# A change to a kernel

A Trainium2 kernel in Tile. Each change is traced through the code before it is run; then its result is given, and at the end why.

## The inputs

From the reference program:

~~~python
D_MODEL = 1024
BATCH = 1
SEQ = 512
DEPTH = 1
GRID_W = 64
CTX_LEN = 256
D_MIX = D_MODEL
HG_WIDTH = D_MIX // 2
HG_HEAD_DIM = 128
HG_HEADS = HG_WIDTH // HG_HEAD_DIM
ML_WIDTH = D_MIX - HG_WIDTH
ML_HEADS = 4
ML_V_DIM = ML_WIDTH // ML_HEADS
ML_QK_DIM = ML_V_DIM // 2
ML_QK_WIDTH = ML_HEADS * ML_QK_DIM
N_ML_GATES = 4 * ML_HEADS
IN_SIZES = (HG_WIDTH, HG_WIDTH, HG_WIDTH, HG_WIDTH, HG_WIDTH, ML_QK_WIDTH, ML_QK_WIDTH, ML_WIDTH, ML_WIDTH, N_ML_GATES)
D_IN = 5 * HG_WIDTH + 2 * ML_QK_WIDTH + 2 * ML_WIDTH + N_ML_GATES
CONV_K = 3
D_FF = 2816
CHUNK = 64
N_MOD = 9
EPS = 1e-6
kernel_name = 'hybrid_hgrn2_mlstm_macaron_dit_layer'
_first_inputs = setup_inputs
_narrow_inputs = setup_inputs
~~~

The reference program's inputs, by name, type and shape:

~~~text
x: float32 [1, 512, 1024]
c: float32 [1, 1024]
ctx: float32 [1, 256, 1024]
c_ctx: float32 [1024]
w_mod: float32 [1, 1024, 9216]
b_mod: float32 [1, 9216]
norm1_w: float32 [1, 1024]
ffn1_w1: float32 [1, 1024, 5632]
ffn1_w2: float32 [1, 2816, 1024]
norm2_w: float32 [1, 1024]
w_in: float32 [1, 1024, 4112]
ml_gate_b: float32 [1, 16]
ml_conv_w: float32 [1, 3, 3, 512]
ml_conv_b: float32 [1, 512]
hg_lb_logits: float32 [2, 2, 512]
hg_norm_w: float32 [1, 512]
ml_norm_w: float32 [1, 512]
w_out: float32 [1, 1024, 1024]
norm3_w: float32 [1, 1024]
ffn2_w1: float32 [1, 1024, 5632]
ffn2_w2: float32 [1, 2816, 1024]
final_norm_w: float32 [1024]
~~~

## The kernel

This version passes the check below. Parts that the changes do not touch are left out, as marked.

~~~python
from contextlib import ExitStack
import concourse.bass as bass
import concourse.tile as tile
from concourse import mybir
from concourse.masks import make_identity
F32 = mybir.dt.float32
F32R = mybir.dt.float32r
AF = mybir.ActivationFunctionType
ALU = mybir.AluOpType
P = 128
DM = 1024
KT = DM // P
NC_ = 256
NL = 512
NT = NC_ + NL
DFF = 2816
NJ = DFF // P
EPS = 1e-6
NMOD = 9
CST, NCST = [], 0
for _n, _w in (("nw", 32), ("bmod", 72), ("gb", 1), ("cw", 36), ("cbias", 4), ("hgw", 4), ("mlw", 4)):
    CST.append((_n, NCST, _w))
    NCST += _w
CTX, LAT, LAT_A, LAT_B = (0, NC_), (NC_, NL), (NC_, 256), (NC_ + 256, 256)
# ... lines 25 to 32 stand in the diff
         "state3 gate4 fin3 gate3").split()
W_MK, W_MQ, W_MV, W_I, W_FF, W_FB, W_Q, W_G, W_O, W_N = 0, 2, 4, 8, 12, 16, 20, 24, 28, 32
class Engine:
    def __init__(self, builder, engine):
        self.builder, self.engine = builder, engine
    def __getattr__(self, name):
        f = getattr(self.engine, name)
        if not callable(f):
            return f
        def issue(*a, **kw):
            r = f(*a, **kw)
            if self.builder.ordered:
                self.builder.tc.keep_in_program_order(r)
            return r
        return issue
class Engines:
    def __init__(self, builder, nc):
        self.sync = nc.sync
        for n in ("tensor", "vector", "scalar", "gpsimd"):
            setattr(self, n, Engine(builder, getattr(nc, n)))
class Space1:
    def __init__(self, builder, pool):
        self.b, self.pool = builder, pool
        self.x = pool.tile([P, KT + 1, NT], F32, name="x")
    def tile(self, shape, dt, name=None, bufs=None):
        return self.pool.tile(shape, dt, name="six", bufs=8)
    half_tile = lambda self, shape: self.tile(shape, F32R)
    quad = lambda self, dt: self.pool.tile([P, DM], dt, name="four", bufs=5)
    pair = lambda self: self.pool.tile([P, DM], F32R, name="two", bufs=2)
    wide = lambda self: self.b.modp.tile([P, NT], F32, name="wm", bufs=2)
    sums = lambda self, j: [self.quad(F32) for _ in range(2)]
    rows = lambda self, j, i: self.x[:, 2 * ((j + 2) % 4) + i, :]
    up = lambda self, j: self.rows(j, 0).rearrange("p (h t) -> p h t", h=2)
    gate = lambda self, j: self.rows(j, 1)
    def last(self):
        t = self.pair()
        return t[:, :DM // 2], t[:, DM // 2:]
    def operands(self):
        ts = {i: [self.half_tile([P, 4, 384]) for _ in range(2)] for i in (1, 0, 2, 3)}
        self.T = [lambda q, t=ts[i]: tuple(x[:, q, :] for x in t) for i in range(4)]
        return [[ts[i]] for i in range(4)]
class Builder:
    ordered = False
    def __init__(self, tc, T, out):
        self.tc, self.T, self.out = tc, T, out
        self.nc = Engines(self, tc.nc)
    def split(self, hi, lo, src):
        nc = self.nc
        nc.scalar.activation(hi, src, AF.Copy)
        nc.vector.tensor_tensor(out=lo, in0=src, in1=hi.bitcast(F32), op=ALU.subtract)
# ... lines 83 to 91 stand in the diff
        nc.scalar.activation(sq, x, AF.Square)
        if lane not in S:
            S[lane] = sq
            return lambda: None
        eng = nc.gpsimd if lane == "p" else nc.vector
        return lambda: eng.tensor_tensor(out=S[lane], in0=S[lane], in1=sq, op=ALU.add)
    def rms_sum(self, accs, n):
        nc, nt = self.nc, n // P
        pss = self.aux.tile([P, 512], F32, name="aux")
        for i, acc in enumerate(accs):
            for t in range(nt):
                nc.tensor.matmul(pss[:, t:t + 1], lhsT=acc[:, t * P:(t + 1) * P], rhs=self.ones[:, 0:1],
                                 start=(i == 0 and t == 0), stop=(i == len(accs) - 1 and t == nt - 1))
        ms = self.small.tile([P, 8], F32, name="hms")[:, :nt]
        self.ts(ms, pss[:, :nt], 1.0 / DM, ALU.mult, EPS, ALU.add)
        return ms
    def rms_diag(self, ms):
        nt = ms.shape[1]
        r = self.small.tile([P, 8], F32, name="hr")[:, :nt]
        self.nc.gpsimd.tensor_tensor(out=r, in0=ms, in1=self.mhalf[:, :nt], op=ALU.pow)
        dg = self.wide("nm_x" if nt > 2 else "dg", nt * P)
        self.tt(dg.rearrange("p (t s) -> p t s", s=P), self.ident.rearrange("p (o s) -> p o s", o=1).broadcast_to([P, nt, P]),
                r.rearrange("p (t o) -> p t o", o=1).broadcast_to([P, nt, P]), ALU.mult)
        return dg
    def wide(self, name, n):
        return self.tmp.tile([P, 512 if name != "dg" else 256], F32, name=name, bufs=1 if name == "dg" else 2)[:, :n]
    def rms_spread(self, dg):
        R = self.aux.tile([P, 512], F32, name="aux")
        self.nc.tensor.matmul(R[:, :dg.shape[1]], lhsT=self.ones, rhs=dg, start=True, stop=True)
        return R
    def rpow(self, ss, n, f):
        ms = self.small.tile([P, 8], F32, name="hms")
        self.ts(ms[:, :n], ss, f, ALU.mult, EPS, ALU.add)
        r = self.small.tile([P, 8], F32, name="hr")
        self.nc.gpsimd.tensor_tensor(out=r[:, :n], in0=ms[:, :n], in1=self.mhalf[:, :n], op=ALU.pow)
        return r[:, :n]
    def seg_x(self, seg, k):
        lo, n = seg
        return self.xc[k][:, lo:lo + n] if lo < NC_ else self.x[k][:, lo - NC_:lo - NC_ + n]
    def seg_norm(self, seg, i, box, keep=None):
        lo, n = seg
        m = self.mod_c if lo < NC_ else self.mod_l
        x, c = (self.xcT, lo) if lo < NC_ else (self.xT, lo - NC_)
        def pair(k):
            R = box["R"]
            pairs = lambda name: self.wide(name, 512).rearrange("p (q t) -> p q t", q=2)
            t = pairs("nm_x")
            u = pairs("nm_y") if keep is None else keep[:, k:k + 2, c:c + n]
            hi, lo_ = self.xhT[:, k:k + 2, lo:lo + n], self.xlT[:, k:k + 2, lo:lo + n]
            self.tt(t, x[:, k:k + 2, c:c + n], R[:, :n].rearrange("p (o t) -> p o t", o=1).broadcast_to([P, 2, n]),
                    ALU.mult)
            for q in range(2):
                kw = dict(scale=m[:, i + 1, k + q:k + q + 1], bias=m[:, i, k + q:k + q + 1])
                self.nc.scalar.activation(hi[:, q], t[:, q], AF.Identity, **kw)
                self.nc.scalar.activation(u[:, q], t[:, q], AF.Identity, **kw)
            self.tt(lo_, u, hi.bitcast(F32), ALU.subtract)
        return [lambda k=k: pair(k) for k in range(0, KT, 2)]
    def tick(self):
        if self.todo:
            f = self.todo.pop(0)
# ... lines 152 to 156 left out
    def after(self, seg, S, then):
        box = {}
        n = seg[1]
        def sums():
            box["ms"] = self.rms_sum(list(S.values()), n)
        def diag():
            box["dg"] = self.rms_diag(box["ms"])
        def spread():
            box["R"] = self.rms_spread(box["dg"])
        more = then(box)
        self.todo += [None, lambda: (sums(), diag()), None, None, spread, *more]
    def mm_seg(self, tiles, seg, last=0):
        lo, n = seg
        def step(k, i):
            wh, wl, bank, c = tiles[i]
            ks = slice(k * P, (k + 1) * P)
            one = i and tiles[i - 1][2] is bank
            two = i + 1 < len(tiles) and tiles[i + 1][2] is bank
            self.gemm3(bank[:, c:c + n], wh[:, ks], wl[:, ks], self.xh[k][:, lo:lo + n], self.xl[k][:, lo:lo + n],
# ... lines 176 to 183 left out
    def mod_tile(self, i, k):
        nc = self.nc
        wm = self.modp.tile([P, DM], F32, name="wm", bufs=2)
        nc.sync.dma_start(out=wm, in_=self.T["w_mod"][i * KT + k])
        for which, dst in ((0, self.mod_l), (1, self.mod_c)):
            if which and i not in CTX_MODS:
                continue
            scr = self.modp.tile([P, DM], mybir.dt.bfloat16, name="mod_scr", bufs=1)
            nc.vector.tensor_tensor_reduce(out=scr, in0=wm, in1=self.cb[:, which, :], scale=1.0, scalar=0.0,
                                           op0=ALU.mult, op1=ALU.add, accum_out=dst[:, i, k:k + 1])
    def mod_finish(self, i, norm=None):
        nc = self.nc
        for which, dst in ((0, self.mod_l), (1, self.mod_c)):
            if which and i not in CTX_MODS:
                continue
            d = dst[:, i, :]
            nc.vector.tensor_tensor(out=d, in0=d, in1=self.bmod[:, i, :], op=ALU.add)
            if i in (1, 4, 7):
                nc.vector.scalar_tensor_tensor(out=d, in0=d, scalar=1.0, in1=self.nw[:, i // 3, :],
# ... lines 203 to 205 left out
    def load_w(self, src, spare=None):
        nc = self.nc
        raw = self.wp.tile([P, DM], F32, name="wraw", bufs=2)
        hi = spare() if spare else self.wp.tile([P, DM], F32R, name="whi")
        lo = spare() if spare else self.wp.tile([P, DM], F32R, name="wlo")
        nc.sync.dma_start(out=raw, in_=src)
        self.split(hi, lo, raw)
        return hi, lo
    def gemm3(self, dst, wh, wl, xh, xl, k, nk, start=None, stop=None):
        nc = self.nc
        s = (k == 0) if start is None else start
        e = (k == nk - 1) if stop is None else stop
        nc.tensor.matmul(dst, lhsT=wh, rhs=xh, start=s, stop=False)
        nc.tensor.matmul(dst, lhsT=wh, rhs=xl, start=False, stop=False)
        nc.tensor.matmul(dst, lhsT=wl, rhs=xh, start=False, stop=e)
    def up_half(self, w1, j, W, c0, T, space):
        nc, H = self.nc, DM // 2
        half = lambda w: (w[:, :H], w[:, H:])
        pair = lambda: (self.wp.tile([P, DM], F32R, name="whi"), self.wp.tile([P, DM], F32R, name="wlo"))
        u, g = (self.wp.tile([P, DM], F32, name="wraw", bufs=2) for _ in range(2))
        for i, raw in ((0, g), (1, u)):
            nc.sync.dma_start(out=raw, in_=w1[j, i])
# ... lines 228 to 237 left out
        yield
        ws = pair()
        self.split(*ws, s21)
        yield
        bank = lambda: self.ps.tile([P, 512], F32, name="mm")[:, :W]
        b, a = bank(), bank()
        def product(bank, w, at, x, start, stop):
            for q in range(4):
                ks = slice(at + q * P, at + (q + 1) * P)
                xh, xl = x(q)
                for i, (l, r) in enumerate(((w[0], xh), (w[0], xl), (w[1], xh))):
                    nc.tensor.matmul(bank, lhsT=l[:, ks], rhs=r, start=(start and q == 0 and i == 0),
                                     stop=(stop and q == 3 and i == 2), skip_group_check=True)
        block = lambda k0, c: lambda q: tuple(t[k0 + q][:, c:c + W] for t in (self.xh, self.xl))
# ... lines 252 to 255 left out
        nc.scalar.copy(out=p1, in_=b)
        product(a, wa, H, block(4, c0), True, True)
        self.tt(p1, a, p1, ALU.add)
        yield
        wr = pair()
        self.split(*wr, s34)
        yield
        product(b, ws, 0, T2, False, True)
        nc.scalar.copy(out=u2, in_=b)
        yield
        c = bank()
        product(c, ws, H, T1, True, True)
        yield
# ... lines 269 to 271 left out
        nc.scalar.copy(out=g2, in_=b)
        self.tt(g2, c, g2, ALU.add)
        yield
        product(b, wd, 0, T4, False, True)
        nc.scalar.activation(g1, b, AF.Silu, scale=-1.0)
        nc.scalar.activation(g2, g2, AF.Silu, scale=-1.0)
# ... lines 278 to 281 left out
        yield sg
# ... lines 283 to 304 left out
    def half_operands(self, x, W, T):
        b11, b12, b21, b22 = (x[:, k:k + 4, c:c + W] for k in (0, 4) for c in (0, W))
        t1, t2, t3, t4 = b11, b22, b12, b21
        def sums():
            self.tt(t1, b11, b12, ALU.subtract)
            self.tt(t3, b22, b12, ALU.subtract)
            self.tt(t2, b22, t1, ALU.add)
            self.tt(t4, t2, b21, ALU.subtract)
            self.ts(t2, t2, -1.0, ALU.mult)
        def part(i, t):
            for q, (hi, lo) in enumerate(T[i]):
                n = 4 // len(T[i])
                self.split(hi, lo, t[:, n * q:n * q + n])
        return [sums] + [lambda i=i, t=t: part(i, t) for i, t in ((1, t2), (0, t1), (2, t3), (3, t4))]
    def down(self, parts, seg, m0, width, pool, gate, S=None, final=None, off=0):
        nc = self.nc
        lo, w = seg
        banks = [pool.tile([P, 512], F32, name="aux" if pool is self.aux else "mm") for _ in range(width)]
        for q, (h, l, ah, al) in enumerate(parts):
            for m in range(m0, m0 + width):
                ms = slice(m * P, (m + 1) * P)
                self.gemm3(banks[m - m0][:, :w], h[:, ms], l[:, ms], ah[:, lo - off:lo - off + w],
                           al[:, lo - off:lo - off + w], q, len(parts))
        for m in range(m0, m0 + width):
            x = self.seg_x(seg, m)
            self.stt(x, banks[m - m0][:, :w], gate[:, m:m + 1], x, ALU.mult, ALU.add)
            if S is not None:
                self.todo_add()
                self.todo_add = self.sq_add(S, m, x, w)
                if final is not None:
                    nc.scalar.activation(x, x, AF.Copy, scale=final[:, m:m + 1])
# ... lines 336 to 338 left out
    def down_last(self, last, segs, then, **kw):
        for i, (seg, gate) in enumerate(segs):
            S = {}
# ... lines 342 to 347 left out
    def ffn1(self, space, first, more, hook, mods, ahead, then):
        nc, T = self.nc, self.T
# ... lines 350 to 352 left out
        def mm(part, half, k, joint=False):
            ws, pss = part
# ... lines 355 to 366 left out
        ps = [(ws, [bank(self.ps, "mm"), bank(self.ps, "mm"), bank(self.aux, "aux") if q else bank(self.ps, "mm")])
# ... lines 368 to 375 left out
        self.ordered = True
        for j, p in enumerate(ps):
            act(p, j, self.tmp.tile([P, NT], F32))
        self.ordered = False
# ... lines 380 to 383 left out
        for j in (2, 3):
# ... lines 385 to 390 left out
            if j == 2:
                ws = [self.load_w(w1[3, half]) for half in range(2)]
# ... lines 393 to 399 left out
        def load_h(g, q):
            k0 = 4 * g + 2 * q
            hi, lo = (space.half_tile([P, 2, NT]) for _ in range(2))
            for i in range(2):
                raw = space.quad(F32)[:, :NT]
# ... lines 405 to 423 left out
        segs = [(seg, m[:, 2, :]) for seg, m in ((LAT_A, self.mod_l), (LAT_B, self.mod_l), (CTX, self.mod_c))]
# ... lines 425 to 442 left out
        for i, (ah, al) in enumerate(group[5]):
            hi, lo = (space.quad(F32R) for _ in range(2))
# ... lines 445 to 449 left out
    def ffn2(self, w1, w2, gate, first, then, final, fast):
# ... lines 451 to 458 left out
        def mm(part, half, k):
            ws, pss = part
# ... lines 461 to 496 left out
        parts, turns, late = [], [], {}
# ... lines 498 to 531 left out
    def fast_operands(self, pool, first=4):
        nc = self.nc
        x = pool.tile([P, KT, NL], F32, name="s")
        low = pool.tile([P, 4, 4, 256], F32R, name="tl")
# ... lines 536 to 541 left out
        return dict(x=x, make=make, t=[part(i) for i in range(4)], pool=pool, first=first)
    def ffn_load(self, w1, j, spare=None):
        ws = [self.load_w(w1[j, 0]), self.load_w(w1[j, 1], spare)]
        return ws, [self.ps.tile([P, 512], F32, name="mm") for _ in range(2)]
    def proj(self, ids, ctx, spare=None):
        nc = self.nc
        psc = self.ps.tile([P, 512], F32, name="mm") if ctx else None
        res = []
        for q, i in enumerate(ids):
            wh, wl = self.load_w(self.T["wi"][i], None if q else spare)
            pl = self.ps.tile([P, 512], F32, name="mm")
# ... lines 553 to 562 left out
        banks = [self.ps.tile([P, 2, 256], F32, name="mm") for _ in range(3)]
# ... lines 564 to 577 left out
    def proj_vg(self, i, put, put_gates):
# ... lines 579 to 581 left out
        ws = []
        for kk in range(2):
            raw = self.wp.tile([P, 4, 256], F32, name="wraw", bufs=2)
            hi, lo = (self.mp.tile([P, 4, 272], F32R, name="d6") for _ in range(2))
# ... lines 586 to 590 left out
            o = self.ps.tile([P, 512], F32, name="mm")[:, :272]
# ... lines 592 to 599 left out
    def tt(self, out, a, b, op):
        self.nc.vector.tensor_tensor(out=out, in0=a, in1=b, op=op)
    def ts(self, out, a, s1, op0, s2=None, op1=None):
        kw = {"op1": op1} if op1 is not None else {}
        self.nc.vector.tensor_scalar(out=out, in0=a, scalar1=s1, scalar2=s2, op0=op0, **kw)
    def stt(self, out, a, s, b, op0, op1):
        self.nc.vector.scalar_tensor_tensor(out=out, in0=a, scalar=s, in1=b, op0=op0, op1=op1)
# ... lines 607 to 610 left out
        (pf, pb), pc = self.proj((W_FF + h, W_FB + h), True)
# ... lines 612 to 619 left out
        (pq,), _ = self.proj((W_Q + h,), False)
# ... lines 621 to 627 left out
    def hg_scan(self, h):
# ... lines 629 to 634 left out
        pd = self.aux.tile([P, 4, P], F32, name="aux")
# ... lines 636 to 640 left out
        for lv in range(7):
            m = 1 << lv
            nb = 64 // m
            pl = self.aux.tile([P, 4, P], F32, name="aux")
# ... lines 645 to 653 left out
            S = n
# ... lines 655 to 669 left out
    def hg_state(self, h):
# ... lines 671 to 675 left out
        for g in range(3):
            steps = [(i, d) for i in (2 * g, 2 * g + 1) if i < 5 for d in (0, 1)]
            pt = self.aux.tile([P, 4, P], F32, name="aux")
# ... lines 679 to 682 left out
            pk = self.aux.tile([P, 4, P], F32, name="aux")
# ... lines 684 to 693 left out
        po = self.aux.tile([P, 4, P], F32, name="aux")
# ... lines 695 to 708 left out
    def features(self, i, x, w):
        pt = self.aux.tile([P, 4, P], F32, name="aux")
# ... lines 711 to 717 left out
        nc.scalar.copy(out=pad[:, 1:9, 1:65], in_=pl.rearrange("p (y x) -> p y x", x=64))
# ... lines 719 to 734 left out
        nc.scalar.copy(out=pad[:, 1:NC_ + 1], in_=pc)
# ... lines 736 to 745 left out
    def ml_rows(self, gates):
        nc = self.nc
        pg, pgc = (self.aux.tile([P, 4, P], F32, name="aux") for _ in range(2))
        for t in range(6):
            nc.tensor.transpose(out=(pgc if t < 2 else pg)[:, t - 2 if t > 1 else t, :], in_=gates[:, t, :],
                                identity=self.ident)
        pg, pgc = (x.rearrange("p c t -> p (c t)") for x in (pg, pgc))
        R = 36
# ... lines 754 to 761 left out
        for dst, r0 in ((i_, 0), (f_, 64)):
# ... lines 763 to 770 left out
        nc.scalar.activation(y_, y_, AF.Exp, scale=-1.0)
# ... lines 772 to 812 left out
        self.dg = self.dram.tile([2, 4, NL], F32, name="dg")
# ... lines 814 to 818 left out
    def ml_cols(self, rT, eT):
# ... lines 820 to 822 left out
        for half in range(2):
            pt = self.aux.tile([P, 4, P], F32, name="aux")
# ... lines 825 to 828 left out
        pe = self.aux.tile([P, 4, P], F32, name="aux")
        for c in range(4):
            nc.tensor.transpose(out=pe[:, c, :], in_=eT[:, (2 + c) * P:(3 + c) * P], identity=self.ident)
        nc.scalar.copy(out=self.cE, in_=pe[:, :, :36])
    def ml_values(self, p):
# ... lines 834 to 836 left out
        if p:
            def put(b, bank):
                nc.scalar.copy(out=v[:, 2 * b:2 * b + 2, :, 0:128], in_=bank.rearrange("p t (h e) -> p t h e", e=128))
# ... lines 840 to 843 left out
        def put(t, x):
            nc.scalar.copy(out=v[:, t, :, 0:128], in_=x.rearrange("p (h e) -> p h e", e=128))
        def put_gates(t, x):
            nc.scalar.copy(out=self.gates[:, t, :].rearrange("p (q o) -> p q o", o=32)[:, :, 0:4],
                           in_=x.rearrange("p (q h) -> p q h", h=4))
        self.proj_vg(W_MV, put, put_gates)
    def ml_pair(self, p):
        nc, mp = self.nc, self.mp
        mk, mq, mv = self.mk[:, p, :], self.mq[:, p, :], self.mv[p]
        IW = mp.tile([P, 2, NT], F32, name="d6")
        for q in range(2):
            src = self.di[:, 2 * p + q, :].rearrange("(o d) t -> o d t", o=1)
            nc.sync.dma_start(out=IW[64 * q:64 * q + 64], in_=src.broadcast_to([64, 2, NT]))
        W = mp.tile([P, 2, 2, 4, P], F32, name="wt", bufs=1)
        src = self.dg[:, 2 * p:2 * p + 2, :].rearrange("(o d) h t -> o d (h t)", o=1)
        nc.sync.dma_start(out=W.rearrange("p d h c t -> p d (h c t)"), in_=src.broadcast_to([P, 2, 2 * NL]))
        for d in range(2):
            w = W[:, d].rearrange("p h c t -> p (h c) t")
            self.tt(w, w, self.pen[:, d, :].rearrange("p (o t) -> p o t", o=1).broadcast_to([P, 8, P]), ALU.add)
            for h in range(2):
                for c in range(4):
                    col = 32 * d + 2 * p + h
                    nc.scalar.activation(W[:, d, h, c, :], W[:, d, h, c, :], AF.Exp, scale=-1.0,
                                         bias=self.cA[:, 2 + c, col:col + 1])
        kt = mp.tile([P, 6, P], F32, name="d6")
        for t0, n in ((0, 4), (4, 2)):
            pt = self.aux.tile([P, 4, P], F32, name="aux")
            for q in range(n):
                nc.tensor.transpose(out=pt[:, q, :], in_=mk[:, (t0 + q) * P:(t0 + q + 1) * P], identity=self.ident)
            nc.scalar.copy(out=kt[:, t0:t0 + n, :], in_=pt[:, :n, :])
        if self.qi is None:
            self.qi = mp.tile([P, 2, 2, NL], F32, name="qi", bufs=1)
# ... lines 876 to 878 left out
        for h in range(2):
            r = slice(64 * h, 64 * h + 64)
            self.tt(qi[r, h], mq[r].rearrange("p (o t) -> p o t", o=1).broadcast_to([64, 2, NL]), IW[r, :, NC_:],
                    ALU.mult)
        yield
        order = ((0, 1, 2, 3, 4), (1, 0, 5, 4, 3))
        C, prev = {}, [None, None]
        for i in range(5):
            for d in range(2):
# ... lines 888 to 892 left out
                pk = self.aux.tile([P, 512], F32, name="aux")
# ... lines 894 to 897 left out
                if i == 0:
                    nc.scalar.copy(out=Cn, in_=pk[:, 0:129])
                else:
                    t = c * P + (P - 1 if d == 0 else 0)
                    self.stt(Cn, prev[d], IW[:, d, t:t + 1], pk[:, 0:129], ALU.mult, ALU.add)
# ... lines 903 to 905 left out
        yield
        hs = mp.tile([P, 4, 2, P], F32, name="hs", bufs=1)
        ssq = self.small.tile([P, 8], F32, name="hss")
        for h in range(2):
            r = slice(64 * h, 64 * h + 64)
            pq = self.aux.tile([P, 4, P], F32, name="aux")
# ... lines 912 to 916 left out
        for c in range(4):
            cs = slice(c * P, (c + 1) * P)
            for h in range(2):
                po = self.aux.tile([P, 2, 256], F32, name="aux")
# ... lines 921 to 926 left out
                self.stt(dv, po[:, :, 128:129], -1.0, em, ALU.mult, ALU.max)
# ... lines 928 to 930 left out
                nc.scalar.activation(x, po[:, 0, 0:128], AF.Copy, scale=dn[:, 0:1])
                self.stt(x, po[:, 1, 0:128], dn[:, 1:2], x, ALU.mult, ALU.add)
                nc.scalar.activation(po[:, 0, 0:128], x, AF.Square, accum_out=ssq[:, 2 * c + h:2 * c + h + 1])
# ... lines 934 to 940 left out
    def gate(self, h):
        nc = self.nc
        (pg,), _ = self.proj(((W_G + h) if h < 4 else (W_O + h - 4),), False)
        s = self.mp.tile([P, NL], F32, name="w2", bufs=self.W2)
# ... lines 945 to 952 left out
    def merged(self, h, i):
        k, lo = (2 * (h - 4) + i, 0) if h >= 4 else (h, NC_ + 256 * i)
        return self.xh[k][:, lo:lo + 256], self.xl[k][:, lo:lo + 256]
    def mixer_start(self, ws):
        bank = lambda: self.ps.tile([P, 512], F32, name="mm")
        bl = [bank() for _ in ws]
        for seg in (LAT_A, LAT_B):
            self.mm_seg([(*w, b, seg[0] - NC_) for w, b in zip(ws, bl)], seg)
        self.flush()
        return ws, bl, bank()
    def mixer(self, st, start):
        nc, tc, T = self.nc, self.tc, self.T
        self.mp = mp = st.enter_context(tc.tile_pool(name="mix", bufs=8))
        self.W2 = 3
        ct = lambda n, shape, dt=F32: mp.tile(shape, dt, name=n, bufs=1)
        self.hv = ct("hv", [P, 6, 512])
        self.mk = mp.tile([P, 2, NT], F32, name="d6")
        self.mq = mp.tile([P, 2, NL], F32, name="d6")
        self.mer = [ct(f"mer{h}", [P, NL]) for h in range(8)]
        self.mv, self.qi = {}, None
        spare = lambda: mp.tile([P, DM], F32R, name="d6")
        ws, bl, bc = start
        self.mm_seg([(*ws[0], bc, 0), (*ws[1], bc, 256)], CTX)
        ck_, ckc = bl, [bc[:, :NC_], bc[:, NC_:]]
        self.st, self.done, box = {}, {}, {}
        def mq(_):
# ... lines 979 to 982 left out
        def iv(q):
            def put(b, bank):
                nc.scalar.copy(out=self.hv[:, 2 * b:2 * b + 2, 256 * q:256 * q + 256], in_=bank)
            self.proj_v(W_I + 2 * q, put)
        def rows(_):
            box["r"] = self.ml_rows(self.gates)
        ops = dict(
            mq=mq, ck=ck, rows=rows, iv=iv,
            cq=lambda q: self.ml_conv_lat(box["q"][q], q, self.mq[:, q, :], 0.125),
            cols=lambda _: self.ml_cols(*box["r"]), vals=self.ml_values, gate=self.gate,
# ... lines 993 to 995 left out
        for x in MIXER:
            if x not in going:
                going[x] = ops[x[:-1]](int(x[-1]))
            if going[x] is not None:
                next(going[x], None)
    def w_out(self, gate, xs, keep):
        nc, T = self.nc, self.T
        ws = []
        for m in range(KT):
            it = iter([self.wo.tile([P, DM], F32R, name=f"wo{m}{x}") for x in "hl"] if m > 2 else [])
            ws.append(self.load_w(self.T["wo"][m], (lambda: next(it)) if m > 2 else None))
            if 3 <= m < 7:
                lo = 2 * (m - 3)
                nc.sync.dma_start(out=self.xT[:, lo:lo + 2, :], in_=xs[:, lo:lo + 2, :])
# ... lines 1010 to 1012 left out
        for i, seg in enumerate((LAT_A, LAT_B)):
            S = {}
            for ms in [(0, 1, 2, 3)] * (1 - i) + [(m,) for m in range(0 if i else 4, KT)]:
                banks = {m: self.ps.tile([P, 512], F32, name="mm") for m in ms}
                for hs in ((4, 5, 6, 7), (0, 1, 2, 3)):
                    for m in ms:
                        for h in hs:
                            hk = slice(h * P, (h + 1) * P)
                            self.gemm3(banks[m][:, :256], ws[m][0][:, hk], ws[m][1][:, hk], *self.merged(h, i), 0, 1,
                                       h == 4, h == 3)
                        self.tick()
                for m in ms:
                    x = self.seg_x(seg, m)
                    self.stt(x, banks[m][:, :256], gate[:, m:m + 1], x, ALU.mult, ALU.add)
                    self.sq_add(S, m, x, 256, "v" * KT)()
            self.after(seg, S, lambda box, seg=seg: self.seg_norm(seg, 6, box, keep))
        it = iter([self.wo.tile([P, DM], F32R, name=f"up{x}") for x in "hl"])
        ps = [self.ffn_load(T["f2w1"], 0), self.ffn_load(T["f2w1"], 1, lambda: next(it))]
        tiles = lambda c: [(*p[0][half], p[1][half], c) for p in ps for half in range(2)]
        self.mm_seg(tiles(0), LAT_A)
        self.flush()
        self.mm_seg(tiles(256), LAT_B, last=4)
        return ps
    def build(self):
        with ExitStack() as st:
            self._build(st)
    def _build(self, st):
        nc, tc, T = self.nc, self.tc, self.T
        pool = lambda name, bufs=1, **kw: st.enter_context(tc.tile_pool(name=name, bufs=bufs, **kw))
        const = pool("const")
        self.small = pool("small", 2)
        self.ps = pool("ps", 5, space=bass.MemoryType.PSUM)
        self.aux = pool("aux", 3, space=bass.MemoryType.PSUM)
        xp = pool("xp")
        self.wp = pool("wp", 3)
        self.dram = pool("dram", 1, space=bass.MemoryType.DRAM)
        ct = lambda n, shape, dt=F32: const.tile(shape, dt, name=n)
        ld = lambda n, shape, dt=F32: (lambda t: (nc.sync.dma_start(out=t, in_=T[n]), t)[1])(ct(n, shape, dt))
        self.ident = ct("ident", [P, P])
        make_identity(tc.nc, self.ident)
        self.ones = ct("ones", [P, P])
        nc.vector.memset(self.ones, 1.0)
        self.mhalf = ct("mhalf", [P, 8])
        nc.vector.memset(self.mhalf, -0.5)
        self.mod_l = ct("mod_l", [P, NMOD, KT])
        self.mod_c = ct("mod_c", [P, 5, KT])
        self.xhT = xp.tile([P, KT, NT], F32R, name="xh")
        self.xlT = xp.tile([P, KT, NT], F32R, name="xl")
        self.xh, self.xl = ([t[:, k, :] for k in range(KT)] for t in (self.xhT, self.xlT))
        self.todo = []
        self.todo_add = lambda: None
        xs = self.dram.tile([P, KT, NL], F32, name="xs")
        with ExitStack() as f1:
            p1 = lambda name, bufs=1, **kw: f1.enter_context(tc.tile_pool(name=name, bufs=bufs, **kw))
            space = self.space = Space1(self, p1("fp1"))
            modps = ExitStack()
            self.modp = modps.enter_context(tc.tile_pool(name="modp", bufs=1))
            xT = space.x
            self.tmp = space
            self.xT, self.xcT = xT[:, :KT, NC_:], xT[:, :KT, :NC_]
            xa = [xT[:, k, :] for k in range(KT)]
            self.x, self.xc = [t[:, NC_:] for t in xa], [t[:, :NC_] for t in xa]
            crow = [space.quad(F32) for _ in range(2)]
            ccol = self.modp.tile([P, KT, 2], F32, name="ccol")
# ... lines 1077 to 1210 stand in the diff
                lv = self.modp.tile([P, 7, P], F32, name="wm", bufs=2)
                nc.sync.dma_start(out=lv, in_=T["lvm"])
                nc.vector.tensor_copy(out=self.lvm, in_=lv)
                self.pen = ct("pen", [P, 2, P], mybir.dt.bfloat16)
                pen = self.modp.tile([P, 2, P], F32, name="wm", bufs=2)
                nc.sync.dma_start(out=pen, in_=T["pen"])
                nc.vector.tensor_copy(out=self.pen, in_=pen)
                lbl = ld("lbl", [P, 2, 8])
                self.lower_bounds(lbl, ct)
            left = [(i, k) for i in range(2, NMOD) for k in range(KT)]
            def hook(j):
                if j == 4:
                    late()
                if left:
                    i, k = left.pop(0)
                    was, self.ordered = self.ordered, True
                    self.mod_tile(i, k)
                    self.ordered = was
                    if k == KT - 1:
                        self.mod_finish(i)
            def mods():
                while left:
                    hook(NJ)
                modps.close()
                self.tmp = p1("tmp1", 2)
            box = {}
            def ahead():
                box["ws"] = [self.load_w(T["wi"][i]) for i in (W_MK, W_MK + 1)]
            def then(seg, b):
                lo, n = seg
                def spill():
                    nc.sync.dma_start(out=xs[:, :, lo - NC_:lo - NC_ + n], in_=self.xT[:, :, lo - NC_:lo - NC_ + n])
                return self.seg_norm(seg, 3, b) + ([spill] if lo >= NC_ else [])
            self.ffn1(space, first, more, hook, mods, ahead, then)
            start = self.mixer_start(box["ws"])
        with ExitStack() as mx:
            self.mixer(mx, start)
        with ExitStack() as f2:
            p2 = lambda name, bufs=1, **kw: f2.enter_context(tc.tile_pool(name=name, bufs=bufs, **kw))
            x2 = p2("x2")
            self.xT = x2.tile([P, KT, NL], F32, name="x")
            self.x = [self.xT[:, k, :] for k in range(KT)]
            self.tmp = p2("tmp2", 2)
            fast = self.fast_operands(p2("fast"))
            with tc.tile_pool(name="wo", bufs=1) as self.wo:
# ... lines 1256 to 1259 left out
            def then(seg, box):
                c, n = seg[0] - NC_, seg[1]
                def pair(k):
                    if k == 0 and c == 0:
                        fin.append(fast["pool"].tile([P, KT, NL], F32, name="s"))
                    o = fin[0][:, k:k + 2, c:c + n]
                    self.tt(o, self.xT[:, k:k + 2, c:c + n],
                            box["R"][:, :n].rearrange("p (o t) -> p o t", o=1).broadcast_to([P, 2, n]), ALU.mult)
                    nc.sync.dma_start(out=outv[:, k:k + 2, c:c + n], in_=o)
                return [lambda k=k: pair(k) for k in range(0, KT, 2)]
            self.ffn2(T["f2w1"], T["f2w2"], self.mod_l[:, 8, :], first, then, self.nw[:, 3, :], fast)
            self.flush()
    def lower_bounds(self, l, ct):
        nc = self.nc
        mx = ct("lb_mx", [P, 8])
        self.lb = ct("lb", [P, 2, 4])
        self.oml = ct("oml", [P, 2, 4])
        lb, om = (t.rearrange("p d h -> p (d h)") for t in (self.lb, self.oml))
        self.tt(mx, l[:, 0], l[:, 1], ALU.max)
        self.tt(l, l, mx.rearrange("p (o x) -> p o x", o=1).broadcast_to([P, 2, 8]), ALU.subtract)
# ... lines 1280 to 1283 left out
        self.ts(om, lb, -1.0, ALU.mult, 1.0, ALU.add)
def layout(inputs):
    import numpy as np
    g = {k: np.asarray(v) for k, v in inputs.items()}
    cols = lambda a: np.ascontiguousarray(a.reshape(-1, P).T)
    r = {}
    xa = np.concatenate([g["ctx"][0], g["x"][0]], 0)
    r["xT"] = xa.T.reshape(KT, P, NT)
    r["cc"] = np.concatenate([g["c"], g["c_ctx"][None]], 0)
    r["ccol"] = r["cc"].reshape(2, KT, P).transpose(2, 1, 0)
    r["w_shift"] = g["w_mod"][0][:, :DM].reshape(KT, P, KT, P).transpose(2, 1, 0, 3)
    r["w_mod"] = g["w_mod"][0].T.reshape(NMOD * KT, P, DM)
    r["bmod"] = g["b_mod"][0].reshape(NMOD, KT, P).transpose(2, 0, 1)
    r["nw"] = np.stack([cols(g["norm1_w"][0]), cols(g["norm2_w"][0]), cols(g["norm3_w"][0]),
                        cols(g["final_norm_w"])], 1)
    for f in (1, 2):
        r[f"f{f}w1"] = g[f"ffn{f}_w1"][0].reshape(KT, P, 2, NJ, P).transpose(3, 2, 1, 0, 4).reshape(NJ, 2, P, DM)
        r[f"f{f}w2"] = g[f"ffn{f}_w2"][0].reshape(NJ, P, DM)
    w2 = r.pop("f1w2")
    r["f1w2"] = w2[:20].reshape(5, 4, P, 4, 2, P).transpose(0, 3, 2, 4, 1, 5).reshape(5, 4, P, DM)
# ... lines 1304 to 1306 left out
    hq, hi, hg, ff, fb, mq, mk, mv, mo, gt = [int(v) for v in o[:10]]
    col = lambda a: a.reshape(KT, P, P).transpose(1, 0, 2).reshape(P, DM)
    wg = []
    gb = np.zeros((P, 1), w.dtype)
    for q, s in enumerate((0, 8, 4, 12)):
        wg.append(w[:, gt + s:gt + s + 4])
# ... lines 1313 to 1316 left out
    for c0 in (mv, mv + 256, hi, hi + 256):
        for half in range(2):
            tiles.append(w[512 * half:512 * half + 512, c0:c0 + 256].reshape(4, P, 256).transpose(1, 0, 2).reshape(P, DM))
# ... lines 1320 to 1325 left out
    r["cbias"] = cols(g["ml_conv_b"][0])
    r["hgw"] = cols(g["hg_norm_w"][0])
    r["mlw"] = cols(g["ml_norm_w"][0])
# ... lines 1329 to 1334 left out
    r["cst"] = np.concatenate([r.pop(n).reshape(P, w) for n, _, w in CST], 1)
    return {k: np.ascontiguousarray(v) for k, v in r.items()}
def kernel(**inputs):
# ... lines 1338 to 1341 left out
    T = {k: nc.dram_tensor(f"in_{k}", a.shape, mybir.dt.from_np(a.dtype), kind="ExternalInput").ap()
         for k, a in arrays.items()}
    out = nc.dram_tensor("out_0", (DM, NL), F32, kind="ExternalOutput").ap()
# ... lines 1345 to 1347 left out
    return r.results[0]["out_0"].T[None].copy()
~~~

## The check

Each version is built for the chip and then run in the instruction-level simulator with its race detector on. The run must end, and the outputs must be finite and agree with the reference within bounds. A version can fail by a data race, a semaphore race, a deadlock, NaN or inf, wrong values, a read of memory that it has not written, or a refusal by the build. The simulator fills memory that was never written with NaN and refuses most reads of bytes that still belong to an earlier tile. Tile gives a tile its slot at its first write; tiles of one tag take their slots in the order in which the code first writes them, while other ready work may be reordered; a deadlock over slots is found when the kernel is built.

## Change 1, to the kernel above

~~~diff
--- before.py
+++ after.py
@@ -25,8 +25,6 @@
 ONES = [(m, 1) for m in range(KT)]
 FOUR = [(0, 4)] + [(m, 1) for m in range(4, KT)]
 CTX_MODS = (0, 1, 2, 3, 4)
-SHIFT_V = (5, 7)
-ROOT_P = (2, 4, 6)
 MIXER = ("iv1 ck0 mq0 vals0 ck1 rows0 cq1 cols0 iv0 vals1 cq0 pair0 pair0 pair0 pair1 prep0 prep0 fin4 scan0 "
          "pair1 scan0 prep1 state0 pair1 prep1 state0 prep2 scan1 scan1 state1 prep2 state1 prep3 scan2 fin0 "
          "fin5 scan2 prep3 gate0 fin1 state2 gate5 state2 scan3 gate1 scan3 gate7 state3 fin2 gate2 gate6 "
@@ -83,9 +81,7 @@
     def sq_add(self, S, k, x, n, lanes="vpvpvpvl"):
         nc = self.nc
         lane = lanes[k]
-        if n > 512:
-            sq = self.tmp.tile([P, n], F32)
-        elif lane in S:
+        if lane in S:
             sq = self.tmp.tile([P, n], F32, name="nm_t", bufs=3)
         else:
             sq = self.tmp.tile([P, n], F32, name="rms_acc", bufs=4)
@@ -1077,134 +1073,154 @@
             for r in range(2):
                 nc.sync.dma_start(out=crow[r][0:1, :], in_=T["cc"][r:r + 1, :])
             nc.sync.dma_start(out=ccol, in_=T["ccol"])
-            for k in range(KT):
-                nc.sync.dma_start(out=xa[k], in_=T["xT"][k])
-            cst = ld("cst", [P, NCST])
+            cst = ct("cst", [P, NCST])
             self.cst = {n: cst[:, a:a + w] for n, a, w in CST}
             self.nw = self.cst["nw"].rearrange("p (i k) -> p i k", k=KT)
             self.bmod = self.cst["bmod"].rearrange("p (i k) -> p i k", k=KT)
             self.gb, self.cbias = self.cst["gb"], self.cst["cbias"]
             self.cw = self.cst["cw"].rearrange("p (g t) -> p g t", t=9)
             self.hgw, self.mlw = self.cst["hgw"], self.cst["mlw"]
-            self.ordered = True
-            nc.scalar.activation(ccol, ccol, AF.Silu)
             self.cb = self.modp.tile([P, 2, DM], F32, name="cb")
-            parts = [(r, q) for r in range(2) for q in range(2)]
-            pcs = [self.ps.tile([P, 512], F32, name="mm") for _ in parts]
-            for pc, (r, q) in zip(pcs, parts):
-                nc.tensor.matmul(pc, lhsT=self.ones[0:1, :], rhs=crow[r][0:1, q * 512:q * 512 + 512], start=True, stop=True)
-            S = {}
-            for k in range(KT):
-                self.sq_add(S, k, xa[k], NT, "vvvvvvlv")()
-                if k in (0, 1, 3, 5):
-                    r, q = parts[(k + 1) // 2]
-                    nc.scalar.activation(self.cb[:, r, q * 512:q * 512 + 512], pcs[2 * r + q], AF.Silu)
-            pc = self.ps.tile([P, 512], F32, name="mm")
-            for _ in range(3):
-                nc.tensor.matmul(pc, lhsT=self.ident, rhs=self.cb[:, 0, :512], start=True, stop=True)
-            b1 = ct("b1", [P, KT])
-            self.ts(b1, self.bmod[:, 1, :], 1.0, ALU.add)
             R = xT[:, KT, :]
-            a1, s1 = ct("a1", [P, KT, 2]), ct("s1", [P, KT, 2])
-            def mod_dot(w, c, dst):
-                scr = self.modp.tile([P, DM], mybir.dt.bfloat16, name="mod_scr", bufs=1)
-                nc.vector.tensor_tensor_reduce(out=scr, in0=w, in1=self.cb[:, c, :], scale=1.0, scalar=0.0,
-                                               op0=ALU.mult, op1=ALU.add, accum_out=dst)
-            wms, wss = {}, {}
+            a1, b1, s1 = ct("a1", [P, KT, 2]), ct("b1", [P, KT]), ct("s1", [P, KT, 2])
+            wms, wss, w = {}, {}, []
             def fetch(k):
                 wms[k] = self.modp.tile([P, DM], F32, name="wm", bufs=2) if k < 2 else self.tmp.tile([P, DM], F32)
                 nc.sync.dma_start(out=wms[k], in_=T["w_mod"][KT + k])
                 wss[k] = space.quad(F32)
-                nc.sync.dma_start(out=wss[k], in_=T["w_mod"][k] if k in SHIFT_V else T["w_shift"][k])
-            def shift(k):
-                ws = wss.pop(k)
-                if k in SHIFT_V:
-                    for c in range(2):
-                        mod_dot(ws, c, s1[:, k, c:c + 1])
-                    self.ts(s1[:, k, :], s1[:, k, :], self.bmod[:, 0, k:k + 1], ALU.add)
-                    return
-                pr = self.ps.tile([P, 512], F32, name="mm") if k < 2 else self.aux.tile([P, 512], F32, name="aux")
-                for q in range(KT):
-                    nc.tensor.matmul(pr[0:2, 0:P], lhsT=ccol[:, q, :], rhs=ws[:, q * P:(q + 1) * P],
-                                     start=(q == 0), stop=(q == KT - 1))
-                row = self.modp.tile([2, P], F32, name="row", bufs=2)
-                nc.scalar.copy(out=row, in_=pr[0:2, 0:P])
-                return row
-            def shift_cols(k, row):
-                if k in SHIFT_V:
-                    return
-                pt = self.ps.tile([P, 512], F32, name="mm") if k < 2 else self.aux.tile([P, 512], F32, name="aux")
-                nc.tensor.transpose(out=pt[:, 0:2], in_=row, identity=self.ident[0:2, 0:2])
-                nc.scalar.activation(s1[:, k, :], pt[:, 0:2], AF.Identity, bias=self.bmod[:, 0, k:k + 1])
-            def scale(k):
-                wm = wms.pop(k)
-                for c in range(2):
-                    mod_dot(wm, c, a1[:, k, c:c + 1])
-                self.ts(a1[:, k, :], a1[:, k, :], b1[:, k:k + 1], ALU.add, self.nw[:, 0, k:k + 1], ALU.mult)
-            def norm_seg(k, w):
-                lo, n = (LAT, CTX)[w]
-                hi, x = self.xh[k][:, lo:lo + n], xa[k][:, lo:lo + n]
-                kw = dict(scale=a1[:, k, w:w + 1], bias=s1[:, k, w:w + 1])
-                nc.scalar.activation(hi, x, AF.Identity, **kw)
-                nc.scalar.activation(x, x, AF.Identity, **kw)
-                self.tt(self.xl[k][:, lo:lo + n], x, hi.bitcast(F32), ALU.subtract)
-            def scaled(k):
-                (nc.gpsimd if k in ROOT_P else nc.vector).tensor_tensor(out=xa[k], in0=xa[k], in1=R, op=ALU.mult)
-            rows = {}
-            def more(k):
-                for q in ((1, 2) if k == 0 else (k + 2,)):
-                    if q >= KT:
-                        return
-                    if q > 1:
-                        if q + 2 < KT:
-                            fetch(q + 2)
-                        if q + 1 < KT:
-                            scaled(q + 1)
-                            scale(q + 1)
-                    yield lambda: rows.__setitem__(q, shift(q)) if q not in SHIFT_V else None
-                    yield lambda: (shift_cols(q, rows.get(q)), norm_seg(q, 0), norm_seg(q, 1),
-                                   shift(q + 1) if q + 1 in SHIFT_V else None)
+                nc.sync.dma_start(out=wss[k], in_=T["w_shift"][k])
             def w_raw(j, half):
                 raw = space.quad(F32) if j else self.wp.tile([P, DM], F32, name="wraw", bufs=2)
                 hi, lo = ([self.wp.tile([P, DM], F32R, name=n) for n in ("whi", "wlo")] if j + half < 2 else
                           [space.pair() for _ in range(2)])
                 nc.sync.dma_start(out=raw, in_=T["f1w1"][j, half])
-                return hi, lo, raw
-            w_hi = lambda w: nc.scalar.activation(w[0], w[2], AF.Copy)
-            w_lo = lambda w: self.tt(w[1], w[2], w[0].bitcast(F32), ALU.subtract)
+                w.append((hi, lo, raw))
+            def x_in(seg):
+                lo, n = seg
+                for k in range(KT):
+                    nc.sync.dma_start(out=xa[k][:, lo:lo + n], in_=T["xT"][k][:, lo:lo + n])
+            def w_hi(i):
+                nc.scalar.activation(w[i][0], w[i][2], AF.Copy)
+            def w_lo(i):
+                self.tt(w[i][1], w[i][2], w[i][0].bitcast(F32), ALU.subtract)
+            def dot(k, c):
+                scr = self.modp.tile([P, DM], mybir.dt.bfloat16, name="mod_scr", bufs=1)
+                nc.vector.tensor_tensor_reduce(out=scr, in0=wms[k], in1=self.cb[:, c, :], scale=1.0, scalar=0.0,
+                                               op0=ALU.mult, op1=ALU.add, accum_out=a1[:, k, c:c + 1])
+            def scale(k, c=slice(0, 2)):
+                self.ts(a1[:, k, c], a1[:, k, c], b1[:, k:k + 1], ALU.add, self.nw[:, 0, k:k + 1], ALU.mult)
+            def shift(k):
+                pr = self.aux.tile([P, 512], F32, name="aux")
+                for q in range(KT):
+                    nc.tensor.matmul(pr[:, 0:2], lhsT=wss[k][:, q * P:(q + 1) * P], rhs=ccol[:, q, :],
+                                     start=(q == 0), stop=(q == KT - 1))
+                nc.scalar.activation(s1[:, k, :], pr[:, 0:2], AF.Identity, bias=self.bmod[:, 0, k:k + 1])
+            cols = lambda t, seg: t[:, seg[0]:seg[0] + seg[1]]
+            def root(k, i, r=None):
+                seg = (LAT, CTX)[i]
+                x = cols(xa[k], seg)
+                self.stt(x, x, a1[:, k, i:i + 1], cols(R, seg) if r is None else r, ALU.mult, ALU.mult)
+            def high(k, i):
+                nc.scalar.activation(cols(self.xh[k], (LAT, CTX)[i]), cols(xa[k], (LAT, CTX)[i]), AF.Identity,
+                                     bias=s1[:, k, i:i + 1])
+            def low(k, i):
+                seg = (LAT, CTX)[i]
+                self.stt(cols(self.xl[k], seg), cols(xa[k], seg), s1[:, k, i:i + 1],
+                         cols(self.xh[k], seg).bitcast(F32), ALU.add, ALU.subtract)
+            def whole(k):
+                for i, seg in enumerate((LAT, CTX)):
+                    x = cols(xa[k], seg)
+                    nc.scalar.activation(x, x, AF.Identity, bias=s1[:, k, i:i + 1])
+            x_in(LAT)
+            nc.sync.dma_start(out=cst, in_=T["cst"])
             fetch(0)
-            w = [w_raw(0, 0), w_raw(0, 1), w_raw(1, 0), w_raw(1, 1)]
+            w_raw(0, 0)
+            w_raw(0, 1)
+            x_in(CTX)
             fetch(1)
-            accs = list(S.values())[::-1]
-            mod_dot(wms[0], 0, a1[:, 0, 0:1])
-            ms = [self.rms_sum([a[:, lo:lo + n] for a in accs], n) for lo, n in (LAT, CTX)]
-            w_hi(w[0])
-            w_hi(w[1])
-            row = shift(0)
-            mod_dot(wms[0], 1, a1[:, 0, 1:2])
-            dg = [self.rms_diag(m) for m in ms]
-            self.ts(a1[:, 0, :], a1[:, 0, :], b1[:, 0:1], ALU.add, self.nw[:, 0, 0:1], ALU.mult)
-            pR = [self.rms_spread(d) for d in dg]
-            shift_cols(0, row)
-            w_lo(w[0])
-            segs = list(zip((LAT, CTX), pR))
-            for (lo, n), r in segs:
-                self.tt(xa[0][:, lo:lo + n], xa[0][:, lo:lo + n], r[:, :n], ALU.mult)
-            w_lo(w[1])
-            norm_seg(0, 0)
-            w_hi(w[2])
-            norm_seg(0, 1)
-            for (lo, n), r in segs:
-                nc.scalar.copy(out=R[:, lo:lo + n], in_=r[:, :n])
-            w_hi(w[3])
-            w_lo(w[2])
+            w_raw(1, 0)
+            w_raw(1, 1)
+            self.ordered = True
+            nc.scalar.activation(ccol, ccol, AF.Silu)
+            parts = [(r, q) for r in range(2) for q in range(2)]
+            pcs = [self.ps.tile([P, 512], F32, name="mm") for _ in parts]
+            for pc, (r, q) in zip(pcs, parts):
+                nc.tensor.matmul(pc, lhsT=self.ones[0:1, :], rhs=crow[r][0:1, q * 512:q * 512 + 512], start=True, stop=True)
+            SL, SC = {}, {}
+            for k in range(KT):
+                self.sq_add(SL, k, cols(xa[k], LAT), NL, "vvvvvvlv")()
+                if k in (2, 4, 5, 6):
+                    i = (2, 4, 5, 6).index(k)
+                    r, q = parts[i]
+                    nc.scalar.activation(self.cb[:, r, q * 512:q * 512 + 512], pcs[i], AF.Silu)
+            self.ts(b1, self.bmod[:, 1, :], 1.0, ALU.add)
+            ms = self.rms_sum(list(SL.values())[::-1], NL)
+            dg = self.rms_diag(ms)
+            shift(0)
+            dot(0, 0)
+            pl = self.rms_spread(dg)
+            w_hi(0)
+            scale(0, slice(0, 1))
+            root(0, 0, pl)
+            dot(0, 1)
+            scale(0, slice(1, 2))
+            high(0, 0)
+            nc.scalar.copy(out=cols(R, LAT), in_=pl)
+            low(0, 0)
+            w_lo(0)
+            w_hi(1)
+            w_lo(1)
+            for k in range(KT):
+                self.sq_add(SC, k, cols(xa[k], CTX), NC_, "vavbvcvd")()
+            ms = self.rms_sum(list(SC.values()), NC_)
+            dg = self.rms_diag(ms)
+            dot(1, 0)
+            pc = self.rms_spread(dg)
+            root(0, 1, pc[:, :NC_])
+            high(0, 1)
+            nc.scalar.copy(out=cols(R, CTX), in_=pc[:, :NC_])
+            dot(1, 1)
+            low(0, 1)
             scale(1)
-            self.tt(xa[1], xa[1], R, ALU.mult)
-            w_lo(w[3])
+            shift(1)
+            w_hi(2)
+            root(1, 0)
+            root(1, 1)
+            w_hi(3)
+            w_lo(2)
+            high(1, 0)
+            high(1, 1)
+            w_lo(3)
+            low(1, 0)
+            low(1, 1)
             fetch(2)
             fetch(3)
-            scaled(2)
-            scale(2)
+            whole(0)
+            def scaled(k):
+                dot(k, 0)
+                dot(k, 1)
+                scale(k)
+                root(k, 0)
+                root(k, 1)
+            def more(k):
+                if k == 0:
+                    scaled(2)
+                if k + 4 < KT:
+                    fetch(k + 4)
+                if k + 3 < KT:
+                    scaled(k + 3)
+                yield lambda: None
+                yield lambda: None
+                yield lambda: None
+                q = k + 2
+                if q < KT:
+                    shift(q)
+                    for f in (high, low):
+                        f(q, 0)
+                        f(q, 1)
+                if q <= KT:
+                    whole(q - 1)
+                yield lambda: None
             first = [[x[:2] for x in w[2 * q:2 * q + 2]] for q in range(2)]
             def late():
                 self.lvm = ct("lvm8", [P, 7, P], mybir.dt.uint8)
~~~

### Trace

1. Hunks in order.
   - `SHIFT_V` and `ROOT_P` are dropped.
   - `sq_add` loses its `n > 512` branch. Both remaining branches pass a name and `bufs`.
   - `cst` becomes a tile plus a later DMA.
   - x arrives in two column parts, LAT (columns 256 to 767) and CTX (0 to 255).
   - The RMS work is split per segment, with sums `SL` and `SC`.
   - `shift` now puts its result in columns of an `aux` bank. The `row` tag and transposes are gone.
   - `norm_seg` becomes `root`, `high`, `low` and `whole`.
   - `more` now yields four times for every k.
   - The three warm-up matmuls and the GpSimd multiplies are gone.

2. Names. `dot`, `scale`, `shift`, `root`, `high`, `low`, `whole` and `cols` are all defined before their calls. `w` fills in the order (0,0), (0,1), (1,0), (1,1), which is what `first` slices. No printed line still reads the two dropped constants. `scaled` calls only functions defined above it.

3. `cst`. The views are built before the bytes exist. The DMA `out=cst, in_=T["cst"]` is issued right after `x_in(LAT)`. The first read is `self.ts(b1, self.bmod[:, 1, :], ...)`, later in the code, so Tile sees write then read. `shift(0)` and `scale(0, ...)` come later still.

4. Do the `sq_add` names open new tags? `self.tmp` is `space`, and `Space1.tile` ignores them: `name="six", bufs=8`. For `SL` with "vvvvvvlv", k=0 sets v, k=1 to 5 add to v, k=6 sets l and k=7 adds to v. That is eight tiles, of which two stay until `rms_sum`. The ninth is `dg` (nm_x, 512 columns), and it takes the slot of square 1, released by its add. `SC` with "vavbvcvd" sets v, a, b, c, d and adds k=2, 4, 6 to v, so five stay. The `SL` accumulators and the first `dg` are released by PE reads that precede `rms_sum` of CTX on PE. The CTX `dg` and then `wms[2]`, `wms[3]` follow. None waits on a later tile. The largest printed use of the tag is 1536 floats, so a `[P, DM]` tile fits.

5. Tag `four`, five slots. First writes: crow0, crow1, wss0, wss1, raw(1,0), which fill it. The sixth, raw(1,1), waits for crow0, whose readers are the first two broadcast matmuls. Those need only `ones`, crow0 and `pcs` banks. The sync queue may stall there, but every x part, `cst` and `fetch(1)` are issued earlier. wss2 takes crow1's slot, wss3 takes wss0's after `shift(0)`, and wss4 (in `more(0)`) takes wss1's after `shift(1)`. wss5 and wss6 follow raw(1,0) and raw(1,1), released by `w_lo(2)` and `w_lo(3)`. wss7, in `more(3)`, follows wss2, whose `shift(2)` ran in `more(0)`. The chain has no cycle.

6. Pair tiles: would (1,0) and (1,1) need four of a tag with two slots? The test `j + half < 2` sends (0,0), (0,1) and (1,0) to `whi`/`wlo`, three each against `wp` with three. Only (1,1) uses `pair`, twice. The count fits.

7. PSUM. `mm` has five slots and takes four `pcs`, each freed by a Silu at k = 2, 4, 5, 6. `aux` has three: sumsL, pr0, pl. sumsC takes sumsL's slot after the `ms` read, pc takes pr0's after the s1 activation, and pr1 takes pl's after `root(0, 0, pl)` and the copy to R. In program order these releases come before the dependent PE work: Vector does root, Scalar does `high(0, 0)` then the copy, and only then is pr1 needed. Vector and Scalar both read `pl`, but `high(0, 0)` stands between them and itself waits on root. For `pc`, `high(0, 1)` plays that part.

8. `rms_sum` starts only at i=0, t=0. The Trainium skill's PSUM page says a start clears the bank's bits on the written quadrants, and a later write without it overwrites clear columns and then adds. Columns 1 to 3 are therefore right on the first accumulator, and later ones add. LAT gives four columns, CTX two.

9. `shift` orientation. `w_shift` is laid out `[k][p][q][m]`, so lhsT is K=p, M=m, and rhs `ccol[:, q, :]` is K=p, N=2. The result is `[m, c]`, matching `s1[:, k, :]`, and bias column k of `bmod[:, 0]` matches. Column 0 is latent, as in `(LAT, CTX)[i]`. One bank holds one group of two columns, started at q=0.

10. Algebra. Root gives x·(1+scale+b)·nw·R. High adds s1 and rounds. Low computes (x + s1) − hi. `whole` then stores x + s1. The old code stored the same x and residue, up to rounding. `root(0, 0, pl)` has one PSUM input with x and a pointer scalar in SBUF, which VectorE permits. The other roots read R after both copies: `root(1, 0)` follows the LAT copy and `root(1, 1)` the CTX copy.

11. `dot`: `dot(0, 0)` reads `cb[:, 0]`, whose halves are written at k=2 and 4. `dot(0, 1)` reads row 1, written at k=5 and 6. wms0 and wms1 use the two `wm` slots. No `wms` entry is popped any more, but `w` likewise keeps its raw tiles in the passing code, so references alone do not hold slots.

12. `more` by hand.
    - k=0: `scaled(2)`, `fetch(4)`, `scaled(3)`, three empty turns, then `shift(2)`, high and low of 2, `whole(1)`.
    - k=3: `fetch(7)`, `scaled(6)`, then operand 5 and `whole(4)`.
    - k=5: operand 7 and `whole(6)`.
    - k=6: q=8, so only `whole(7)`.
    - k=7: nothing.

    Each k is fetched, scaled and shifted once. 0 and 1 are complete before ffn1, and `whole(0)` precedes it.

13. Does the caller run all four turns, and call for k=6? Its lines are left out. The old generator yielded four times at k=0 and needed all of them for operands 1 and 2, and its lambdas late-bind q, which points to lazy consumption. Its `q >= KT` guard suggests calls at k=6. This is inference, not a printed line, and it remains the main risk: a missed fourth turn would leave xh[2] unwritten, and a missed call at k=6 would leave x[7] unshifted.

14. WAR hazards: `whole(k)` overwrites x in place on Scalar after `low(k)` reads it on Vector, and root overwrites x after Square reads it. Both are tile accesses that Tile orders with semaphores. The CTX DMA touches columns disjoint from the LAT reads. SBUF shrinks by the `row` tag.

15. Weighing. No certain fault was found in slots, banks, values or operand rules. The riskiest new access is `whole(q - 1)` with the operand writes before the fourth yield. It is covered by `if q <= KT` provided the unseen caller takes four turns, as k=0 already required. The forecast is a pass, with wrong values or an unwritten read as the remaining alternatives.

Verdict before the run: it passes the check (chance of passing: 83 in 100).

### Result

The version passed the check. It also gave the right result on a Trainium2 chip.

## Why change 1 passed

A near version read memory that it had not written, or went out of bounds:

~~~text
RuntimeError: Attempt to read data for sbuf tensor a1_104 (id: 19) accessed memory that's partially uninitialized
~~~

From that version to this one (the hunks that bear on the fault; 2 others are left out):

~~~diff
--- before.py
+++ after.py
@@ -1110,6 +1108,6 @@
                 nc.vector.tensor_tensor_reduce(out=scr, in0=wms[k], in1=self.cb[:, c, :], scale=1.0, scalar=0.0,
                                                op0=ALU.mult, op1=ALU.add, accum_out=a1[:, k, c:c + 1])
-            def scale(k):
-                self.ts(a1[:, k, :], a1[:, k, :], b1[:, k:k + 1], ALU.add, self.nw[:, 0, k:k + 1], ALU.mult)
+            def scale(k, c=slice(0, 2)):
+                self.ts(a1[:, k, c], a1[:, k, c], b1[:, k:k + 1], ALU.add, self.nw[:, 0, k:k + 1], ALU.mult)
             def shift(k):
                 pr = self.aux.tile([P, 512], F32, name="aux")
@@ -1163,8 +1161,8 @@
             pl = self.rms_spread(dg)
             w_hi(0)
-            scale(0)
+            scale(0, slice(0, 1))
             root(0, 0, pl)
             dot(0, 1)
-            scale(0)
+            scale(0, slice(1, 2))
             high(0, 0)
             nc.scalar.copy(out=cols(R, LAT), in_=pl)
~~~

The easiest place to break is the early scale of operand 0. `dot(0, 0)` writes only `a1[:, 0, 0:1]` through `accum_out=a1[:, k, c:c + 1]`. Column 1 is not written until `dot(0, 1)`, which stands after `root(0, 0, pl)`.

The near version called `scale(0)` between them. Its body read `a1[:, k, :]`, both columns, so half of the operand had no writer yet. The message, "sbuf tensor a1_104 ... partially uninitialized", names that tensor. It does not name the instruction, but in the printed lines that first `scale(0)` is the only read of a column of `a1` before its write.

This version gives `scale` a column slice and calls `scale(0, slice(0, 1))`, then `scale(0, slice(1, 2))` after `dot(0, 1)`. Each call reads a column already written. Every other call uses the default of both columns, but follows both dots: `scale(1)` after `dot(1, 0)` and `dot(1, 1)`, and `scaled(k)` after its own two. The deciding rule, that a VectorE read of never-written bytes is refused, comes from the stated check and the message.

In the near version column 1's bad result is overwritten by `dot(0, 1)`, and column 0's second scaling comes after `root(0, 0, pl)`, its only printed use. Harm on a chip is therefore doubtful (not run).

The slots, banks and operand layout are as the trace counts them.

The trace in hindsight. The forecast was right. No step tested the column range that `scale` reads against the two `dot` writes, which is the fault of the near version. Step 2 checks only names and the order of `w`, and step 11 checks what `dot` reads, not `a1`.

Step 10 is false in "The other roots read R after both copies": `root(0, 1, pc[:, :NC_])` reads PSUM, and stands before the CTX copy to R. Only the roots of operands 1 to 7 read R.

The slot chains of steps 4 to 7 recount correctly. Step 13 rested on left-out caller lines; the pass settles that its unwritten `xh[2]` and unshifted `x[7]` did not occur. It names no second fault.

To carry over. When a reduction that fills one column per call is split so that its consumer runs between the calls, check that each in-place read covers only the columns already written, not the whole row of columns.
